# A change to a kernel

A Trainium2 kernel in Tile. Each change is traced through the code before it is run; then its result is given, and at the end why.

## The inputs

From the reference program:

~~~python
D_MODEL = 1024
BATCH = 1
SEQ = 512
DEPTH = 1
DEC_BATCH = 1
DEC_SEQ = 1024
PAST_LEN = 128
PLE_DIM = 256
SSD_WIDTH = 1024
SSD_HEAD_DIM = 64
SSD_HEADS = SSD_WIDTH // SSD_HEAD_DIM
SSD_GROUPS = 2
SSD_STATE = 128
SSD_CONV = 5
SSD_CHUNK = 128
XBC_WIDTH = SSD_WIDTH + 2 * SSD_GROUPS * SSD_STATE
HY_WIDTH = 1024
HY_GROUPS = 16
HY_SHORT = 3
HY_EMB = 33
HY_FILTER_HIDDEN = 64
HY_FAST_DECAY = 0.3
HY_SLOW_DECAY = 1.5
HY_DECAY_TARGET = 1e-2
MIX_WIDTH = SSD_WIDTH + HY_WIDTH
IN_COLS = SSD_WIDTH + XBC_WIDTH + 2 * SSD_HEADS + 3 * HY_WIDTH
FFN_HIDDEN = -(-8 * D_MODEL // (3 * 256)) * 256
EPS = 1e-6
kernel_name = "hymba_ssd_hyena_bidir_encoder"
~~~

The reference program's inputs, by name, type and shape:

~~~text
x_prompt: float32 [1, 512, 1024]
x_sample: float32 [1, 1024, 1024]
p_prompt: float32 [1, 1, 512, 256]
p_sample: float32 [1, 1, 1024, 256]
norm_mix_pre: float32 [1, 1024]
w_in: float32 [1, 1024, 5664]
ssd_conv_w: float32 [1, 5, 1536]
ssd_conv_b: float32 [1, 1536]
ssd_dt_bias: float32 [1, 2, 16]
ssd_a_log: float32 [1, 2, 16]
ssd_d: float32 [1, 16]
ssd_norm_w: float32 [1, 1024]
hy_conv_w: float32 [1, 3, 3072]
hy_conv_b: float32 [1, 3072]
hy_f_w1: float32 [1, 33, 64]
hy_f_b1: float32 [1, 64]
hy_f_w2: float32 [1, 64, 64]
hy_f_b2: float32 [1, 64]
hy_f_w3: float32 [1, 64, 64]
hy_f_b3: float32 [1, 64]
hy_f_w4: float32 [1, 64, 2048]
hy_f_freq: float32 [1, 64]
hy_bias: float32 [1, 1024]
hy_norm_w: float32 [1, 1024]
w_out: float32 [1, 2048, 1024]
norm_mix_post: float32 [1, 1024]
norm_ffn_pre: float32 [1, 1024]
w_gate: float32 [1, 1024, 2816]
w_up: float32 [1, 1024, 2816]
w_down: float32 [1, 2816, 1024]
norm_ffn_post: float32 [1, 1024]
ple_norm_pre: float32 [1, 1024]
w_ple_gate: float32 [1, 1024, 1024]
w_ple_proj: float32 [1, 256, 1024]
ple_norm_post: float32 [1, 1024]
~~~

## The kernel

This version passes the check below. Parts that the changes do not touch are left out, as marked.

~~~python
import functools
import math
from contextlib import ExitStack
import numpy as np
import concourse.bass as bass
import concourse.tile as tile
from concourse import mybir
from concourse.masks import make_identity
F32 = mybir.dt.float32
F32R = mybir.dt.float32r
BF16 = mybir.dt.bfloat16
AF = mybir.ActivationFunctionType
ALU = mybir.AluOpType
PSUM = bass.MemoryType.PSUM
D = 1024
LP, LS = 512, 1024
EPS = 1e-6
FFN = 2816
NF = FFN // 128
KAPPA = float(np.float32(math.sqrt(0.5)))
MAGIC = 12582912.0
TWO_PI = 2.0 * math.pi
# ... lines 23 to 25 left out
def shape_constants():
    out = {}
    for nm, L in (("p", LP), ("s", LS)):
        R = L // 128
# ... lines 30 to 34 left out
        cs = np.stack([np.cos(ang), np.sin(ang)], axis=2)
# ... lines 36 to 44 left out
        lo = math.log(1e-2) / 1.5
        hi = math.log(1e-2) / 0.3
# ... lines 47 to 54 left out
def urgent(f):
    @functools.wraps(f)
    def g(self, *a, **kw):
        with self.tc.high_priority():
            return f(self, *a, **kw)
    return g
class Seq:
    def __init__(self, nm, L, x, p, out):
        self.nm, self.L, self.x, self.p, self.out = nm, L, x, p, out
        self.R = L // 128
        self.nc = L // 128
        self.ng = L // 512
class Kern:
    def __init__(self, ctx, tc, ins, outs, cst):
        self.ctx, self.tc, self.nc, self.I, self.cst = ctx, tc, tc.nc, ins, cst
        self.P = Seq("p", LP, ins["x_prompt"][0], ins["p_prompt"][0, 0], outs[0][0])
        self.S = Seq("s", LS, ins["x_sample"][0], ins["p_sample"][0, 0], outs[1][0])
        self.n = 0
        for q in (self.P, self.S):
            d = lambda nm, shp: tc.dram_tile(shp, F32, name=f"{nm}_{q.nm}")
            L, R = q.L, q.R
# ... lines 76 to 87 left out
    def pool(self, name, bufs=1, side="left", **kw):
        return self.tc.tile_pool(name=name, bufs=bufs, side=side, **kw)
    def T(self, pool, shape, tag, dt=F32, bufs=None):
        self.n += 1
        if isinstance(pool, dict):
            pool, tag, bufs = pool[tag]
        kw = {} if bufs is None else {"bufs": bufs}
        return pool.tile(shape, dt, tag=tag, name=f"{tag}_{self.n}", **kw)
    def gps(self):
        return self.T(self.gpool, [128, 2, 512], "g")
    def stream(self, nm):
        self.apool, self.sp = self.pools[nm]
    def aps(self):
        return self.T(self.apool, [128, 512], "a")
    def setup(self):
        nc, I = self.nc, self.I
        cp = self.ctx.enter_context(self.pool("const"))
        self.wp = self.ctx.enter_context(self.pool("w", bufs=3))
        self.gpool = self.ctx.enter_context(self.pool("gps", bufs=2, space=PSUM))
        self.pools = {}
        for nm, n in (("m", 1), ("x", 3)):
            self.pools[nm] = (self.ctx.enter_context(self.pool("aps_" + nm, bufs=n, space=PSUM)),
                              self.ctx.enter_context(self.pool("small_" + nm, bufs=8)))
        self.stream("m")
        self.ident = self.T(cp, [128, 128], "ident")
        make_identity(nc, self.ident)
        self.nhalf = self.T(cp, [128, 32], "nhalf")
        nc.gpsimd.memset(self.nhalf, -0.5)
        self.tri = self.T(cp, [128, 3, 128], "tri")
        nc.sync.dma_start(self.tri, self.cst["tri"])
        def cols(tag, vecs):
            n = sum(v.shape[0] for v in vecs)
            st = self.T(cp, [128, 128], "cst_" + tag)
            nc.gpsimd.memset(st, 0.0)
            r = 0
            for v in vecs:
                k = v.shape[0]
                nc.scalar.dma_start(st[r:r + k, :], v)
                r += k
            ps = self.aps()
            nc.tensor.transpose(ps[:, 0:128], st, self.ident)
            t = self.T(cp, [128, 128], "cols_" + tag)
            nc.vector.tensor_copy(t, ps[:, 0:128])
            res, r = [], 0
            for v in vecs:
                k = v.shape[0]
                res.append(t[:, r:r + k])
                r += k
            assert n <= 128
            return res
        def ch(nm):
            return I[nm][0].rearrange("(k p) -> k p", p=128)
        (self.c_mixpre, self.c_ssdn, self.c_hyn, self.c_ffnpre, self.c_plepre, cw, cb) = cols(
            "a", [ch("norm_mix_pre"), ch("ssd_norm_w"), ch("hy_norm_w"), ch("norm_ffn_pre"),
                  ch("ple_norm_pre"), I["ssd_conv_w"][0].rearrange("w (k p) -> (w k) p", p=128),
                  ch("ssd_conv_b")])
        self.c_scw = cw.rearrange("p (w k) -> p w k", w=5)
        self.c_scb = cb
        hw, self.c_hcb = cols(
            "b", [I["hy_conv_w"][0].rearrange("w (k p) -> (w k) p", p=128), ch("hy_conv_b")])
        self.c_hcw = hw.rearrange("p (w k) -> p w k", w=3)
        def row(nm, src, n):
            t = self.T(cp, [128, n], nm)
            nc.scalar.dma_start(t, src.to_broadcast([128, n]))
            return t
        self.r_dtb = row("r_dtb", I["ssd_dt_bias"].rearrange("a d h -> a (d h)"), 32)
        alog = row("r_alog", I["ssd_a_log"].rearrange("a d h -> a (d h)"), 32)
        self.r_A = self.T(cp, [128, 32], "r_A")
        nc.scalar.activation(self.r_A, alog, AF.Exp)
        nc.vector.tensor_scalar(self.r_A, self.r_A, -1.0, None, ALU.mult)
        self.r_D = row("r_D", I["ssd_d"], 16)
        for q in (self.P, self.S):
            q.dt = self.T(cp, [128, q.nc, 32], "dt_" + q.nm)
    def load_w(self, src, a, b):
        nc = self.nc
        st = self.T(self.wp, [128, a, b], "wst")
        nc.sync.dma_start(st, src)
        hi = self.T(self.wp, [128, a, b], "whi", F32R)
        nc.scalar.activation(hi, st, AF.Copy)
        lo = self.T(self.wp, [128, a, b], "wlo", F32R)
        nc.gpsimd.tensor_tensor(out=lo, in0=st, in1=hi.bitcast(F32), op=ALU.subtract)
        return hi, lo
    def mm3(self, ps, l, r, first, last):
        nc = self.nc
        (lh, ll), (rh, rl) = l, r
        nc.tensor.matmul(ps, lh, rh, start=first, stop=False)
        nc.tensor.matmul(ps, lh, rl, start=False, stop=False)
        nc.tensor.matmul(ps, ll, rh, start=False, stop=last)
    def rstd(self, ss, n, w=1):
        nc = self.nc
        t = self.T(self.sp, [128, 16], "rs_t")
        nc.vector.tensor_scalar(t[:, :w], ss, 1.0 / n, EPS, ALU.mult, ALU.add)
        r = self.T(self.sp, [128, 16], "rs_r")
        nc.gpsimd.tensor_tensor(out=r[:, :w], in0=t[:, :w], in1=self.nhalf[:, :w], op=ALU.pow)
        return r[:, :w]
    def sumsq(self, pool, x):
        ss = self.T(self.sp, [128, 1], "ss")
        junk = self.T(pool, [128, x.shape[-1]], "junk", BF16, bufs=1)
        self.nc.scalar.activation(junk, x, AF.Square, accum_out=ss)
        return ss
    @urgent
    def norm_T(self, pool, xs, gain, uh, ul, off):
        nc = self.nc
        for x in xs:
            r = self.rstd(self.sumsq(pool, x), D)
            nc.vector.tensor_scalar(x, x, r, None, ALU.mult)
        for k in range(8):
            ps = self.aps()
            for j, x in enumerate(xs):
                nc.tensor.transpose(ps[:, j * 128:(j + 1) * 128], x[:, k * 128:(k + 1) * 128],
                                    self.ident)
            h = uh[:, k, off:off + 512]
            nc.scalar.activation(h, ps, AF.Copy, scale=gain[:, k:k + 1])
            nc.vector.scalar_tensor_tensor(ul[:, k, off:off + 512], ps, gain[:, k:k + 1],
                                           h.bitcast(F32), ALU.mult, ALU.subtract)
    @urgent
    def make_u(self, q, g, pool, upool):
        nc = self.nc
        uh = self.T(upool, [128, 8, 512], "uh", F32R)
        ul = self.T(upool, [128, 8, 512], "ul", F32R)
        xs = []
        for j in range(4):
            x = self.T(pool, [128, 1024], "tok" if j == 3 else "cv", bufs=2 if j == 3 else None)
            nc.sync.dma_start(x, q.x[g * 512 + j * 128:g * 512 + (j + 1) * 128, :])
            xs.append(x)
        self.norm_T(pool, xs, self.c_mixpre, uh, ul, 0)
        return uh, ul
    def win_T(self, q, u, c0, w=128):
        src = self.I["w_in"][0][:, c0:c0 + w].rearrange("(k p) m -> p k m", p=128)
        hi, lo = self.load_w(src, 8, w)
        ps = self.gps()
        for g in range(q.ng):
            uh, ul = u[g]
            for k in range(8):
                self.mm3(ps[:w, g, :], (hi[:, k, :], lo[:, k, :]), (uh[:, k], ul[:, k]),
                         k == 0, k == 7)
        return ps.rearrange("p a b -> p (a b)")[:w, :q.L]
    def conv(self, q, ps, out, wcol, bcol, width):
        nc = self.nc
        L, c = q.L, width // 2
        nc.scalar.activation(out, ps, AF.Identity, scale=wcol(c), bias=bcol)
        for w in range(width):
            d = w - c
            if d == 0:
                continue
            a, b = max(0, -d), L - max(0, d)
            nc.vector.scalar_tensor_tensor(out[:, a:b], ps[:, a + d:b + d], wcol(w), out[:, a:b],
                                           ALU.mult, ALU.add)
    def to_tokens(self, q, pool, srcs, dst, view):
        nc = self.nc
        n = len(srcs)
        t = self.T(pool, [128, n, 128], "tok", bufs=2)
        for i in range(0, n, 4):
            ps = self.aps()
            for j in range(4):
                nc.tensor.transpose(ps[:, j * 128:(j + 1) * 128], srcs[i + j], self.ident)
            nc.scalar.activation(t[:, i:i + 4, :], ps.rearrange("p (a b) -> p a b", a=4), AF.Copy)
        nc.scalar.dma_start(dst, t)
    def project(self, q, pool, u):
        nc, I = self.nc, self.I
        L = q.L
        def xbc(i):
            ps = self.win_T(q, u, 1024 + i * 128)
            c = self.T(pool, [128, L], "cv")
            self.conv(q, ps, c, lambda w: self.c_scw[:, w, i:i + 1], self.c_scb[:, i:i + 1], 5)
            nc.scalar.activation(c, c, AF.Silu)
            return c
        def chunks(c):
            return [c[:, j * 128:(j + 1) * 128] for j in range(q.nc)]
        for i in range(8, 12):
            c = xbc(i)
            if i < 10:
                nc.scalar.dma_start(q.bt[i - 8], c)
                self.to_tokens(q, pool, chunks(c), q.bk.rearrange("(c p) n -> p c n", p=128)[
                    :, :, (i - 8) * 128:(i - 7) * 128], None)
            else:
                nc.scalar.dma_start(q.ct[i - 10], c)
        ps = self.win_T(q, u, 2560, 32)
        dr = self.T(pool, [32, L], "tok", bufs=2)
        nc.scalar.activation(dr, ps, AF.Copy)
        ps = self.aps()
        for c in range(q.nc):
            nc.tensor.transpose(ps[:, c * 32:(c + 1) * 32], dr[:, c * 128:(c + 1) * 128], self.ident[0:32, 0:32])
        nc.vector.tensor_copy(q.dt, ps[:, :q.nc * 32].rearrange("p (c h) -> p c h", c=q.nc))
        for i in range(8):
            c = xbc(i)
            self.to_tokens(q, pool, chunks(c), q.xs.rearrange("(c p) n -> p c n", p=128)[
                :, :, i * 128:(i + 1) * 128], None)
        for i in range(4):
            ws = [self.load_w(I["w_in"][0][kh * 512:(kh + 1) * 512, i * 256:(i + 1) * 256].rearrange(
                "(k p) m -> p k m", p=128), 4, 256) for kh in range(2)]
            for b in range(q.nc // 4):
                pz = self.gps().rearrange("p a b -> p (a b)").rearrange("p (c n) -> p c n", c=4)
                for t in range(4):
                    s = slice(t * 128, (t + 1) * 128)
                    uh, ul = u[b]
                    for k in range(8):
                        hi, lo = ws[k // 4]
                        self.mm3(pz[:, t, :], (uh[:, k, s], ul[:, k, s]),
                                 (hi[:, k % 4, :], lo[:, k % 4, :]), k == 0, k == 7)
                zt = self.T(pool, [128, 4, 256], "tok", bufs=2)
                nc.scalar.activation(zt, pz, AF.Silu)
                nc.scalar.dma_start(q.z.rearrange("(c p) n -> p c n", p=128)[
                    :, b * 4:(b + 1) * 4, i * 256:(i + 1) * 256], zt)
    def project_hy(self, q, pool, u):
        nc = self.nc
        L, R = q.L, q.R
        for i in range(8):
            tl = []
            for part in (1, 2, 0):
                j = part * 8 + i
                ps = self.win_T(q, u, 2592 + j * 128)
                c = self.T(pool, [128, L], "cv")
                self.conv(q, ps, c, lambda w: self.c_hcw[:, w, j:j + 1], self.c_hcb[:, j:j + 1], 3)
                tl.append(c)
            x1, v, x0 = tl
            nc.gpsimd.tensor_tensor(out=x1, in0=x1, in1=v, op=ALU.mult)
            for src, dst in ((x1, q.g), (x0, q.x0)):
                sv = src.rearrange("p (m r) -> p r m", r=R)
                self.to_tokens(q, pool, [sv[:, r, :] for r in range(R)],
                               dst.rearrange("r m c -> m r c")[:, :, i * 128:(i + 1) * 128], None)
    def ssd(self, q):
        nc = self.nc
        C = q.nc
        with self.pool("ssdk_" + q.nm, side="right") as kp:
            with self.pool("ssdp_" + q.nm, side="right") as pp:
                prep = self.ssd_prep(q, kp, pp)
            with self.pool("ssd_" + q.nm, side="right") as sp:
                self.ssd_main(q, sp, *prep)
    def ssd_prep(self, q, kp, sp):
        nc = self.nc
        C = q.nc
        def dtile(tag, pool=None):
            return self.T(pool or sp, [128, C, 32], tag)
        def bc(r):
            return r.rearrange("p (o h) -> p o h", o=1).to_broadcast([128, C, 32])
# ... lines 324 to 369 left out
        nc.vector.tensor_tensor(out=dbf, in0=acs[:, :, 16:32], in1=acs[:, :, 0:16], op=ALU.subtract)
        nc.vector.tensor_scalar(nb, acs[:, :, 16:32], -1.0, None, ALU.mult)
        return dt, ea, et, wd, dbf, nb
    def ssd_main(self, q, sp, dt, ea, et, wd, dbf, nb):
        nc = self.nc
        C = q.nc
        if True:
            def hb(t):
                return t.rearrange("p (h o) -> p h o", o=1).to_broadcast([128, 8, 64])
            def h3(t):
                return t.rearrange("p (h e) -> p h e", h=8)
            def load(c, g, names):
                r = slice(c * 128, (c + 1) * 128)
                src = {"x": (q.xs[r, g * 512:(g + 1) * 512], 512), "z": (q.z[r, g * 512:(g + 1) * 512], 512),
                       "bk": (q.bk[r, g * 128:(g + 1) * 128], 128), "bt": (q.bt[g][:, r], 128),
                       "ct": (q.ct[g][:, r], 128)}
                res = []
                for nm in names:
                    s, w = src[nm]
                    t = self.T(sp, [128, w], "l" + nm, bufs=3 if nm in ("x", "ct", "bk") else 2)
                    nc.sync.dma_start(t, s)
                    res.append(t)
                return res
            def state(prev, nxt, x, bk, c, g, d):
                hs = slice(d * 16 + g * 8, d * 16 + g * 8 + 8)
                xw = self.T(sp, [128, 512], "xw", bufs=2)
                nc.gpsimd.tensor_tensor(out=h3(xw), in0=h3(x), in1=hb(wd[:, c, hs]), op=ALU.mult)
                ps = self.aps()
                nc.tensor.matmul(ps, bk, xw, start=True, stop=True)
                if prev is None:
                    nc.scalar.activation(nxt, ps, AF.Copy)
                else:
                    nc.vector.tensor_tensor(out=h3(nxt), in0=h3(prev), in1=hb(et[:, c, hs]), op=ALU.mult)
                    nc.vector.tensor_tensor(out=nxt, in0=nxt, in1=ps, op=ALU.add)
            def stage_a(c, g):
                rw = self.T(sp, [128, 2, 8, 128], "rw")
                for d in range(2):
                    nc.sync.dma_start(
                        rw[:, d], q.rows[d, c:c + 1, g * 8:(g + 1) * 8, :].to_broadcast([128, 8, 128]))
                xt, zt, bk, bt, ct = load(c, g, ("x", "z", "bk", "bt", "ct"))
                ps = self.aps()
                nc.tensor.matmul(ps[:, 0:128], bt, ct, start=True, stop=True)
                su, sl = self.T(sp, [128, 128], "su", bufs=2), self.T(sp, [128, 128], "sl", bufs=2)
                nc.vector.tensor_tensor(out=su, in0=ps[:, 0:128], in1=self.tri[:, 0, :], op=ALU.mult)
                nc.vector.tensor_tensor(out=sl, in0=ps[:, 0:128], in1=self.tri[:, 1, :], op=ALU.mult)
                E = self.T(sp, [128, 8, 128], "E", bufs=2)
                W = self.T(sp, [128, 8, 128], "W")
# ... lines 417 to 425 left out
                return xt, zt, bk, ct, E
            def stage_b(c, g, pb, pf, xt, zt, bk, ct, M):
                py = self.aps()
                for h in range(8):
                    nc.tensor.matmul(py[:, h * 64:(h + 1) * 64], M[:, h], xt[:, h * 64:(h + 1) * 64],
                                     start=True, stop=True)
                y = self.T(sp, [128, 512], "y", bufs=2)
                nc.gpsimd.tensor_tensor(out=h3(y), in0=h3(xt),
                                        in1=hb(self.r_D[:, g * 8:(g + 1) * 8]), op=ALU.mult)
                nc.vector.tensor_tensor(out=y, in0=y, in1=py, op=ALU.add)
                nf = None
                if c < C - 1:
                    nf = self.T(sp, [128, 512], "pf", bufs=2)
                    state(pf, nf, xt, bk, c, g, 0)
                for d, prev in ((0, pf), (1, pb[:, c, :] if c < C - 1 else None)):
                    if prev is None:
                        continue
                    po = self.aps()
                    nc.tensor.matmul(po, ct, prev, start=True, stop=True)
                    yo = self.T(sp, [128, 512], "yo")
                    hs = slice(d * 16 + g * 8, d * 16 + g * 8 + 8)
                    nc.vector.tensor_tensor(out=h3(yo), in0=h3(po), in1=hb(ea[:, c, hs]), op=ALU.mult)
                    nc.vector.tensor_tensor(out=y, in0=y, in1=yo, op=ALU.add)
                nc.vector.tensor_tensor(out=y, in0=y, in1=zt, op=ALU.mult)
                r = self.rstd(self.sumsq(sp, y), 512)
                nc.vector.tensor_scalar(y, y, r, None, ALU.mult)
                return nf, y
            def stage_c(c, g, y):
                pt = self.aps()
                mt = self.T(sp, [128, 4, 128], "mt", bufs=2)
                for j in range(4):
                    nc.tensor.transpose(pt[:, j * 128:(j + 1) * 128], y[:, j * 128:(j + 1) * 128], self.ident)
                for j in range(4):
                    k = g * 4 + j
                    nc.scalar.activation(mt[:, j], pt[:, j * 128:(j + 1) * 128], AF.Copy,
                                         scale=self.c_ssdn[:, k:k + 1])
                nc.scalar.dma_start(q.mix[g * 4:(g + 1) * 4, :, c * 128:(c + 1) * 128].rearrange(
                    "k p t -> p k t"), mt)
            units = [(c, g) for g in range(2) for c in range(C)]
            ready, done = {}, {}
            pb = pf = None
            for i in range(len(units) + 2):
                if i < len(units):
                    c, g = units[i]
                    ready[i] = stage_a(c, g)
                if 0 <= i - 1 < len(units):
                    c, g = units[i - 1]
                    if c == 0:
                        pf = None
                        pb = self.T(sp, [128, C, 512], "pb")
                        for cc in range(C - 1, 0, -1):
                            xt, bk = load(cc, g, ("x", "bk"))
                            state(None if cc == C - 1 else pb[:, cc, :], pb[:, cc - 1, :], xt, bk, cc, g, 1)
                    pf, done[i - 1] = stage_b(c, g, pb, pf, *ready.pop(i - 1))
                if 0 <= i - 2:
                    stage_c(*units[i - 2], done.pop(i - 2))
    def fwd(self, q, sp, fw, sig, out, need):
        nc = self.nc
        R = q.R
        V = nc.vector
        def tt(o, a, b, op):
            V.tensor_tensor(out=o, in0=a, in1=b, op=op)
        banks = {}
        def base(r0):
            ps = self.aps().rearrange("p (r c n) -> p r c n", r=2, c=2)
            for r in range(2):
                for c in range(2):
                    nc.tensor.matmul(ps[:, r, c], fw[:, r0 + r, c], sig[:, r0 + r], start=True, stop=True)
            return ps
        if R == 8:
            h4 = self.T(sp, [128, 4, 2, 128], "b4")
            for i in range(2):
                nc.scalar.activation(h4[:, 2 * i:2 * i + 2], base(4 + 2 * i), AF.Copy)
            sm = self.T(sp, [128, 2, 4, 2, 128], "b8", bufs=self.b8)
            for i in range(2):
# ... lines 501 to 504 left out
            X = sm[:, 0]
# ... lines 506 to 529 left out
            def comb(o, a, b, sgn):
                if ph == 0:
                    tt(o, a, b, ALU.add if sgn > 0 else ALU.subtract)
                else:
                    V.scalar_tensor_tensor(o, b, sgn * KAPPA, a, ALU.mult, ALU.add)
# ... lines 535 to 546 left out
    def inv(self, q, sp, Y):
        nc = self.nc
        R = q.R
        V = nc.vector
        def tt(o, a, b, op):
            V.tensor_tensor(out=o, in0=a, in1=b, op=op)
# ... lines 553 to 557 left out
        X = sm[:, 0]
        X8 = X.rearrange("p s c n -> p (s c) n")
        p0, p1, m0, n = (pm[:, 0, i] for i in range(4))
# ... lines 561 to 566 left out
        p0, p1, m0, n = (pm[:, 1, i] for i in range(4))
# ... lines 568 to 578 left out
        of = out.rearrange("p r c n -> p r (c n)")
# ... lines 580 to 585 left out
    def filt(self, q):
        nc, I = self.nc, self.I
        L, R = q.L, q.R
        with self.pool("filt_" + q.nm, bufs=1, side="right") as sp:
            with self.pool("filtm_" + q.nm, bufs=1, side="right") as mp:
                H, w4, br, fw = self.filt_mlp(q, sp, mp)
            with self.pool("filtw_" + q.nm, bufs=2, side="right") as wk:
                self.b8 = 2
                self.filt_spec(q, sp, wk, H, w4, br, fw)
    def filt_mlp(self, q, sp, mp):
        nc, I = self.nc, self.I
        L, R = q.L, q.R
        if True:
# ... lines 599 to 620 left out
            H = self.T(sp, [128, L], "H")
# ... lines 622 to 643 left out
    def filt_spec(self, q, sp, wk, H, w4, br, fw):
        nc = self.nc
        L, R = q.L, q.R
        if True:
            for b in range(8):
                cb = slice(b * 128, (b + 1) * 128)
                wn = self.T(sp, [128, R, 128], "wn", bufs=2)
                nc.sync.dma_start(wn, self.cst["win_" + q.nm][:, :, cb])
                Ks = self.T(sp, [128, R, 2, 128], "Ks")
                for i, need in enumerate(("cos", "sin")):
                    sg = self.T(sp, [128, R, 128], "sg")
                    for r0 in range(0, R, 4):
                        ps = self.aps().rearrange("p (r n) -> p r n", r=4)
                        for r in range(4):
                            rr = r0 + r
                            nc.tensor.matmul(ps[:, r], H[:, rr * 128:(rr + 1) * 128], w4[:, i, cb],
                                             start=True, stop=True)
                        nc.vector.tensor_tensor(out=sg[:, r0:r0 + 4], in0=ps, in1=wn[:, r0:r0 + 4], op=ALU.mult)
                    if i == 0:
                        nc.vector.tensor_tensor(out=sg[0:1, 0], in0=sg[0:1, 0], in1=br[:, cb], op=ALU.add)
                    self.fwd(q, wk, fw, sg, Ks, need)
                nc.gpsimd.dma_start(q.K[b], Ks.rearrange("p r c n -> p (r c n)"))
    def longconv(self, q):
        nc = self.nc
        L, R = q.L, q.R
        with self.pool("fft_" + q.nm, bufs=1, side="right") as base, \
                self.pool("fftw_" + q.nm, bufs=4, side="right") as sp:
            self.b8 = 4
            fw = self.T(base, [128, R, 2, 128], "fw")
            iv = self.T(base, [128, R, 2, 128], "iv")
            nc.sync.dma_start(fw, self.cst["fwd_" + q.nm])
            nc.sync.dma_start(iv, self.cst["inv_" + q.nm])
            def stage_f(b):
                gt = self.T(sp, [128, R, 128], "b4")
                nc.sync.dma_start(gt, q.g.rearrange("r m c -> m r c")[:, :, b * 128:(b + 1) * 128])
                return self.fwd(q, sp, fw, gt, None, "both")
            def stage_g(b, U):
                K = self.T(sp, [128, R, 2, 128], "K", bufs=1)
                nc.sync.dma_start(K.rearrange("p r c n -> p (r c n)"), q.K[b])
                V = self.T(sp, [128, R, 2, 128], "b8", bufs=self.b8)
                nc.gpsimd.tensor_tensor(out=V, in0=U, in1=K[:, :, ::-1], op=ALU.mult)
                nc.vector.tensor_tensor(out=K, in0=U, in1=K, op=ALU.mult)
                nc.vector.tensor_tensor(out=K[:, :, 0], in0=K[:, :, 0], in1=K[:, :, 1], op=ALU.subtract)
                nc.gpsimd.tensor_tensor(out=K[:, :, 1], in0=V[:, :, 0], in1=V[:, :, 1], op=ALU.add)
                X = self.inv(q, sp, K)
                x0 = self.T(sp, [128, R, 128], "b4")
                nc.sync.dma_start(x0, q.x0.rearrange("r m c -> m r c")[:, :, b * 128:(b + 1) * 128])
                for r0 in range(0, R, 4):
                    ps = self.aps().rearrange("p (r n) -> p r n", r=4)
                    for r in range(4):
                        for c in range(2):
                            nc.tensor.matmul(ps[:, r], iv[:, r0 + r, c], X[:, r0 + r, c],
                                             start=c == 0, stop=c == 1)
                    nc.vector.tensor_tensor(out=x0[:, r0:r0 + 4], in0=ps, in1=x0[:, r0:r0 + 4], op=ALU.mult)
                sq = self.T(sp, [128, R * 2, 64], "b4")
                y2 = x0.rearrange("p r (a e) -> p (r a) e", a=2)
                nc.scalar.activation(sq, y2, AF.Square)
                ss = self.T(self.sp, [128, 16], "hss")
                nc.vector.tensor_reduce(ss[:, :R * 2], sq, mybir.AxisListType.X, ALU.add)
                rs = self.rstd(ss[:, :R * 2], 64, R * 2)
                nc.vector.tensor_tensor(out=y2, in0=y2, in1=rs.rearrange("p (a o) -> p a o", o=1).to_broadcast(
                    [128, R * 2, 64]), op=ALU.mult)
                return x0
            def stage_h(b, y):
                mt = self.T(sp, [128, L], "b4")
                mv = mt.rearrange("p (m r) -> p r m", r=R)
                for r0 in range(0, R, 4):
                    ps = self.aps()
                    for r in range(4):
                        nc.tensor.transpose(ps[:, r * 128:(r + 1) * 128], y[:, r0 + r], self.ident)
                    nc.scalar.activation(mv[:, r0:r0 + 4], ps.rearrange("p (r n) -> p r n", r=4), AF.Copy,
                                         scale=self.c_hyn[:, b:b + 1])
                nc.scalar.dma_start(q.mix[8 + b], mt)
            U, Y = {}, {}
            for i in range(10):
                if i < 8:
                    U[i] = stage_f(i)
                if 0 <= i - 1 < 8:
                    Y[i - 1] = stage_g(i - 1, U.pop(i - 1))
                if i >= 2:
                    stage_h(i - 2, Y.pop(i - 2))
    def tok_gemm(self, lh, ll, nk, wsrc, krow0, evac):
        for nch in range(2):
            cs = slice(nch * 512, (nch + 1) * 512)
            pss = [self.gps(), self.gps()]
            for k0 in range(0, nk, 2):
                kn = min(2, nk - k0)
                hi, lo = self.load_w(wsrc[krow0 + k0 * 128:krow0 + (k0 + kn) * 128, cs].rearrange(
                    "(k p) n -> p k n", p=128), kn, 512)
                for k in range(kn):
                    kk = k0 + k
                    for t in range(4):
                        s = slice(t * 128, (t + 1) * 128)
                        self.mm3(pss[t // 2][:, t % 2], (lh[:, kk, s], ll[:, kk, s]), (hi[:, k], lo[:, k]),
                                 kk == 0, kk == nk - 1)
            for t in range(4):
                evac(nch, t, pss[t // 2][:, t % 2])
    @urgent
    def post(self, pool, acc, row, res, t0, dst):
        nc = self.nc
        rw = self.T(pool, [128, 1024], "row", bufs=1)
        nc.sync.dma_start(rw, self.I[row].to_broadcast([128, 1024]))
        for t in range(4):
            a = acc[:, t]
            r = self.rstd(self.sumsq(pool, a), D)
            rt = self.T(pool, [128, 1024], "t4", bufs=3)
            nc.sync.dma_start(rt, res[t0 + t * 128:t0 + (t + 1) * 128, :])
            nc.vector.scalar_tensor_tensor(a, a, r, rw, ALU.mult, ALU.mult)
            nc.vector.tensor_tensor(out=a, in0=a, in1=rt, op=ALU.add)
            nc.gpsimd.dma_start(dst[t0 + t * 128:t0 + (t + 1) * 128, :], a)
    def outproj(self, q, g, pool, acc, half, slot):
        nc = self.nc
        ts = slice(g * 512, (g + 1) * 512)
        mh = self.T(pool, [128, 8, 512], "uh" + slot, F32R)
        ml = self.T(pool, [128, 8, 512], "ul" + slot, F32R)
        for k in range(8):
            st = self.T(pool, [128, 512], "mst")
            nc.sync.dma_start(st, q.mix[half * 8 + k][:, ts])
            nc.scalar.activation(mh[:, k], st, AF.Copy)
            nc.vector.tensor_tensor(out=ml[:, k], in0=st, in1=mh[:, k].bitcast(F32), op=ALU.subtract)
        def evac(nch, t, ps):
            a = acc[:, t, nch * 512:(nch + 1) * 512]
            if half == 0:
                nc.scalar.activation(a, ps, AF.Copy)
            else:
                nc.vector.tensor_tensor(out=a, in0=a, in1=ps, op=ALU.add)
        self.tok_gemm(mh, ml, 8, self.I["w_out"][0], half * 1024, evac)
        if half == 1:
            self.post(pool, acc, "norm_mix_post", q.x, g * 512, q.h1)
    def new_acc(self, pool):
        return self.T(pool, [128, 4, 1024], "acc")
    def prep(self, pool, acc, gain, slot):
        uh = self.T(pool, [128, 8, 512], "uh" + slot, F32R)
        ul = self.T(pool, [128, 8, 512], "ul" + slot, F32R)
        self.norm_T(pool, [acc[:, t] for t in range(4)], gain, uh, ul, 0)
        return uh, ul
    def ffn(self, q, g, pool, u):
        nc, I = self.nc, self.I
        uh, ul = u
        acc2 = self.new_acc(pool)
        m0 = 0
        for si, cnt in enumerate((5, 5, 4, 4, 4)):
            hh = self.T(pool, [128, 5, 512], "hh", F32R, bufs=1)
            hl = self.T(pool, [128, 5, 512], "hl", F32R, bufs=1)
            for j in range(cnt):
                cs = slice((m0 + j) * 128, (m0 + j + 1) * 128)
                ps = self.gps()
                for i, w in enumerate((I["w_gate"][0], I["w_up"][0])):
                    hi, lo = self.load_w(w[:, cs].rearrange("(k p) m -> p k m", p=128), 8, 128)
                    for k in range(8):
                        self.mm3(ps[:, i], (hi[:, k], lo[:, k]), (uh[:, k], ul[:, k]), k == 0, k == 7)
                t = self.T(pool, [128, 512], "mst")
                nc.scalar.activation(t, ps[:, 0], AF.Silu)
                nc.vector.tensor_tensor(out=t, in0=t, in1=ps[:, 1], op=ALU.mult)
                nc.scalar.activation(hh[:, j], t, AF.Copy)
                nc.vector.tensor_tensor(out=hl[:, j], in0=t, in1=hh[:, j].bitcast(F32), op=ALU.subtract)
            def evac(nch, t, ps):
                a = acc2[:, t, nch * 512:(nch + 1) * 512]
                if si == 0:
                    nc.scalar.activation(a, ps, AF.Copy)
                else:
                    nc.vector.tensor_tensor(out=a, in0=a, in1=ps, op=ALU.add)
            self.tok_gemm(hh, hl, cnt, I["w_down"][0], m0 * 128, evac)
            m0 += cnt
        self.post(pool, acc2, "norm_ffn_post", q.h1, g * 512, q.h2)
    def ple_prep(self, q, g, pool, slot):
        acc = self.new_acc(pool)
        for t in range(4):
            self.nc.sync.dma_start(acc[:, t], q.h2[g * 512 + t * 128:g * 512 + (t + 1) * 128, :])
        return self.prep(pool, acc, self.c_plepre, slot)
    def ple(self, q, g, pool, u):
        nc, I = self.nc, self.I
        uh, ul = u
        ph = self.T(pool, [128, 2, 512], "hh", F32R, bufs=1)
        pl = self.T(pool, [128, 2, 512], "hl", F32R, bufs=1)
        pts = self.T(pool, [128, 4, 256], "t4", bufs=3)
        nc.sync.dma_start(pts, q.p[g * 512:(g + 1) * 512, :].rearrange("(t p) k -> p t k", p=128))
        for k in range(2):
            ps = self.aps()
            for t in range(4):
                nc.tensor.transpose(ps[:, t * 128:(t + 1) * 128], pts[:, t, k * 128:(k + 1) * 128], self.ident)
            nc.scalar.activation(ph[:, k], ps, AF.Copy)
            nc.vector.tensor_tensor(out=pl[:, k], in0=ps, in1=ph[:, k].bitcast(F32), op=ALU.subtract)
        ga = self.new_acc(pool)
        def ev_gate(nch, t, ps):
            nc.scalar.activation(ga[:, t, nch * 512:(nch + 1) * 512], ps, AF.Sigmoid)
        def ev_proj(nch, t, ps):
            a = ga[:, t, nch * 512:(nch + 1) * 512]
            nc.vector.tensor_tensor(out=a, in0=a, in1=ps, op=ALU.mult)
        self.tok_gemm(uh, ul, 8, I["w_ple_gate"][0], 0, ev_gate)
        self.tok_gemm(ph, pl, 2, I["w_ple_proj"][0], 0, ev_proj)
        return ga
    def ple_post(self, q, g, pool, ga):
        self.post(pool, ga, "ple_norm_post", q.h2, g * 512, q.out)
    def build(self):
        self.setup()
        P, S = self.P, self.S
        with self.pool("u", bufs=2) as up, self.pool("pj", bufs=3) as pj:
            up0 = self.make_u(P, 0, pj, up)
            self.stream("x")
            self.filt(P)
            self.filt(S)
            self.stream("m")
            self.project(P, pj, [up0])
            self.stream("x")
            self.ssd(P)
            self.stream("m")
            us0 = self.make_u(S, 0, pj, up)
            self.project_hy(P, pj, [up0])
            self.stream("x")
            self.longconv(P)
            self.stream("m")
            us = [us0, self.make_u(S, 1, pj, up)]
            self.project(S, pj, us)
            self.stream("x")
            self.ssd(S)
            self.stream("m")
            self.project_hy(S, pj, us)
            self.stream("x")
            self.longconv(S)
            self.stream("m")
        with self.pool("tail_p") as tp:
            pl = {t: (tp, t, n) for t, n in (("acc", 1), ("mst", 2), ("t4", 2), ("row", 1), ("junk", 1),
                                             ("hh", 1), ("hl", 1))}
            pl["uhA"] = pl["uhB"] = (tp, "uh", 1)
            pl["ulA"] = pl["ulB"] = (tp, "ul", 1)
            acc = self.new_acc(pl)
            self.outproj(P, 0, pl, acc, 0, "A")
            self.outproj(P, 0, pl, acc, 1, "A")
            self.ffn(P, 0, pl, self.prep(pl, acc, self.c_ffnpre, "A"))
        with self.pool("ts_u", side="right") as tu, self.pool("ts_h") as th, self.pool("ts_a") as ta, \
                self.pool("ts_t") as tt:
            pl = {t: (p, t, n) for p, t, n in ((ta, "acc", 3), (tu, "mst", 3), (tt, "t4", 3), (tt, "row", 1),
                                               (tt, "junk", 1), (th, "hh", 1), (th, "hl", 1), (tu, "uhA", 1),
                                               (tu, "ulA", 1), (tu, "uhB", 1), (tu, "ulB", 1))}
            a0, a1 = self.new_acc(pl), self.new_acc(pl)
            self.outproj(S, 0, pl, a0, 0, "A")
            self.outproj(S, 1, pl, a1, 0, "B")
            self.outproj(S, 0, pl, a0, 1, "A")
            u0 = self.prep(pl, a0, self.c_ffnpre, "B")
            self.outproj(S, 1, pl, a1, 1, "A")
            u1 = self.prep(pl, a1, self.c_ffnpre, "A")
            self.ffn(S, 0, pl, u0)
            u3p = self.ple_prep(P, 0, pl, "B")
            self.ffn(S, 1, pl, u1)
            u30 = self.ple_prep(S, 0, pl, "A")
            ga = self.ple(P, 0, pl, u3p)
            u31 = self.ple_prep(S, 1, pl, "B")
            self.ple_post(P, 0, pl, ga)
            ga = self.ple(S, 0, pl, u30)
            self.ple_post(S, 0, pl, ga)
            ga = self.ple(S, 1, pl, u31)
            self.ple_post(S, 1, pl, ga)
_INS = ["x_prompt", "x_sample", "p_prompt", "p_sample", "norm_mix_pre", "w_in", "ssd_conv_w", "ssd_conv_b",
# ... lines 898 to 901 left out
_OUTS = [((1, LP, D), "float32"), ((1, LS, D), "float32")]
def kernel(**inputs):
# ... lines 904 to 907 left out
    for name in _INS:
        a = np.ascontiguousarray(inputs[name])
        arrays[f"in_{name}"] = a
        ins[name] = nc.dram_tensor(f"in_{name}", a.shape, mybir.dt.from_np(a.dtype), kind="ExternalInput").ap()
    for name, a in shape_constants().items():
        a = np.ascontiguousarray(a)
        arrays[f"cst_{name}"] = a
        cst[name] = nc.dram_tensor(f"cst_{name}", a.shape, mybir.dt.from_np(a.dtype), kind="ExternalInput").ap()
    for i, (shape, dtype) in enumerate(_OUTS):
        outs.append(nc.dram_tensor(f"out_{i}", shape, mybir.dt.from_np(np.dtype(dtype)), kind="ExternalOutput").ap())
# ... lines 918 to 922 left out
~~~

## The check

Each version is built for the chip and then run in the instruction-level simulator with its race detector on. The run must end, and the outputs must be finite and agree with the reference within bounds. A version can fail by a data race, a semaphore race, a deadlock, NaN or inf, wrong values, a read of memory that it has not written, or a refusal by the build. The simulator fills memory that was never written with NaN and refuses most reads of bytes that still belong to an earlier tile. Tile gives a tile its slot at its first write; tiles of one tag take their slots in the order in which the code first writes them, while other ready work may be reordered; a deadlock over slots is found when the kernel is built. The race detector takes semaphore waits and drains, with what follows from them, as order. Queue order serves between TensorE's matmuls and transposes, except in the row-tile case below; on another engine it does not order a compute instruction's write after an earlier compute instruction's read, whatever the distance. It also counts as data races, when nothing orders them, two engines on one PSUM bank and 32-partition quadrant, reads included; two matmuls from different row tiles of one tiling mode into one bank and quadrant; and two Pool instructions in which different Q7 cores both read or both write the same 16 partitions, the cores being counted from each operand's start partition. A wait on an engine's compute instruction covers its earlier compute instructions. Most reads of SBUF or PSUM bytes last written under another tensor's name are refused, padding included.

## Change 1, to the kernel above

~~~diff
--- before.py
+++ after.py
@@ -107,7 +107,7 @@
         self.pools = {}
         for nm, n in (("m", 1), ("x", 3)):
             self.pools[nm] = (self.ctx.enter_context(self.pool("aps_" + nm, bufs=n, space=PSUM)),
-                              self.ctx.enter_context(self.pool("small_" + nm, bufs=8)))
+                              self.ctx.enter_context(self.pool("small_" + nm, bufs=6)))
         self.stream("m")
         self.ident = self.T(cp, [128, 128], "ident")
         make_identity(nc, self.ident)
@@ -192,7 +192,9 @@
             r = self.rstd(self.sumsq(pool, x), D)
             nc.vector.tensor_scalar(x, x, r, None, ALU.mult)
         for k in range(8):
-            ps = self.aps()
+            if k % 2 == 0:
+                pair = self.gps()
+            ps = pair[:, k % 2]
             for j, x in enumerate(xs):
                 nc.tensor.transpose(ps[:, j * 128:(j + 1) * 128], x[:, k * 128:(k + 1) * 128],
                                     self.ident)
@@ -207,14 +209,15 @@
         ul = self.T(upool, [128, 8, 512], "ul", F32R)
         xs = []
         for j in range(4):
-            x = self.T(pool, [128, 1024], "tok" if j == 3 else "cv", bufs=2 if j == 3 else None)
+            x = self.T(pool, [128, 1024], "cv")
             nc.sync.dma_start(x, q.x[g * 512 + j * 128:g * 512 + (j + 1) * 128, :])
             xs.append(x)
         self.norm_T(pool, xs, self.c_mixpre, uh, ul, 0)
         return uh, ul
-    def win_T(self, q, u, c0, w=128):
-        src = self.I["w_in"][0][:, c0:c0 + w].rearrange("(k p) m -> p k m", p=128)
-        hi, lo = self.load_w(src, 8, w)
+    def load_win(self, c0, w=128):
+        return self.load_w(self.I["w_in"][0][:, c0:c0 + w].rearrange("(k p) m -> p k m", p=128), 8, w)
+    def win_T(self, q, u, c0, w=128, pre=None):
+        hi, lo = pre or self.load_win(c0, w)
         ps = self.gps()
         for g in range(q.ng):
             uh, ul = u[g]
@@ -243,11 +246,30 @@
                 nc.tensor.transpose(ps[:, j * 128:(j + 1) * 128], srcs[i + j], self.ident)
             nc.scalar.activation(t[:, i:i + 4, :], ps.rearrange("p (a b) -> p a b", a=4), AF.Copy)
         nc.scalar.dma_start(dst, t)
-    def project(self, q, pool, u):
+    def project_z(self, q, pool, u, blocks):
+        nc, I = self.nc, self.I
+        for i in range(4):
+            ws = [self.load_w(I["w_in"][0][kh * 512:(kh + 1) * 512, i * 256:(i + 1) * 256].rearrange(
+                "(k p) m -> p k m", p=128), 4, 256) for kh in range(2)]
+            for b in blocks:
+                pz = self.gps().rearrange("p a b -> p (a b)").rearrange("p (c n) -> p c n", c=4)
+                uh, ul = u[b]
+                for t in range(4):
+                    s = slice(t * 128, (t + 1) * 128)
+                    for k in range(8):
+                        hi, lo = ws[k // 4]
+                        self.mm3(pz[:, t, :], (uh[:, k, s], ul[:, k, s]),
+                                 (hi[:, k % 4, :], lo[:, k % 4, :]), k == 0, k == 7)
+                zt = self.T(pool, [128, 4, 256], "tok", bufs=2)
+                nc.scalar.activation(zt, pz, AF.Silu)
+                nc.scalar.dma_start(q.z.rearrange("(c p) n -> p c n", p=128)[
+                    :, b * 4:(b + 1) * 4, i * 256:(i + 1) * 256], zt)
+    def project(self, q, pool, u, pre=()):
         nc, I = self.nc, self.I
         L = q.L
+        pre = list(pre)
         def xbc(i):
-            ps = self.win_T(q, u, 1024 + i * 128)
+            ps = self.win_T(q, u, 1024 + i * 128, pre=pre.pop(0) if pre else None)
             c = self.T(pool, [128, L], "cv")
             self.conv(q, ps, c, lambda w: self.c_scw[:, w, i:i + 1], self.c_scb[:, i:i + 1], 5)
             nc.scalar.activation(c, c, AF.Silu)
@@ -273,22 +295,6 @@
             c = xbc(i)
             self.to_tokens(q, pool, chunks(c), q.xs.rearrange("(c p) n -> p c n", p=128)[
                 :, :, i * 128:(i + 1) * 128], None)
-        for i in range(4):
-            ws = [self.load_w(I["w_in"][0][kh * 512:(kh + 1) * 512, i * 256:(i + 1) * 256].rearrange(
-                "(k p) m -> p k m", p=128), 4, 256) for kh in range(2)]
-            for b in range(q.nc // 4):
-                pz = self.gps().rearrange("p a b -> p (a b)").rearrange("p (c n) -> p c n", c=4)
-                for t in range(4):
-                    s = slice(t * 128, (t + 1) * 128)
-                    uh, ul = u[b]
-                    for k in range(8):
-                        hi, lo = ws[k // 4]
-                        self.mm3(pz[:, t, :], (uh[:, k, s], ul[:, k, s]),
-                                 (hi[:, k % 4, :], lo[:, k % 4, :]), k == 0, k == 7)
-                zt = self.T(pool, [128, 4, 256], "tok", bufs=2)
-                nc.scalar.activation(zt, pz, AF.Silu)
-                nc.scalar.dma_start(q.z.rearrange("(c p) n -> p c n", p=128)[
-                    :, b * 4:(b + 1) * 4, i * 256:(i + 1) * 256], zt)
     def project_hy(self, q, pool, u):
         nc = self.nc
         L, R = q.L, q.R
@@ -386,13 +392,16 @@
                 res = []
                 for nm in names:
                     s, w = src[nm]
-                    t = self.T(sp, [128, w], "l" + nm, bufs=3 if nm in ("x", "ct", "bk") else 2)
+                    t = self.T(sp, [128, w], "l" + nm, bufs=3 if nm in ("ct", "bk") else 2)
                     nc.sync.dma_start(t, s)
                     res.append(t)
                 return res
             def state(prev, nxt, x, bk, c, g, d):
                 hs = slice(d * 16 + g * 8, d * 16 + g * 8 + 8)
                 xw = self.T(sp, [128, 512], "xw", bufs=2)
+                if x is None:
+                    x = xw
+                    nc.sync.dma_start(x, q.xs[c * 128:(c + 1) * 128, g * 512:(g + 1) * 512])
                 nc.gpsimd.tensor_tensor(out=h3(xw), in0=h3(x), in1=hb(wd[:, c, hs]), op=ALU.mult)
                 ps = self.aps()
                 nc.tensor.matmul(ps, bk, xw, start=True, stop=True)
@@ -452,7 +461,7 @@
                 return nf, y
             def stage_c(c, g, y):
                 pt = self.aps()
-                mt = self.T(sp, [128, 4, 128], "mt", bufs=2)
+                mt = self.T(sp, [128, 4, 128], "mt")
                 for j in range(4):
                     nc.tensor.transpose(pt[:, j * 128:(j + 1) * 128], y[:, j * 128:(j + 1) * 128], self.ident)
                 for j in range(4):
@@ -474,8 +483,8 @@
                         pf = None
                         pb = self.T(sp, [128, C, 512], "pb")
                         for cc in range(C - 1, 0, -1):
-                            xt, bk = load(cc, g, ("x", "bk"))
-                            state(None if cc == C - 1 else pb[:, cc, :], pb[:, cc - 1, :], xt, bk, cc, g, 1)
+                            bk, = load(cc, g, ("bk",))
+                            state(None if cc == C - 1 else pb[:, cc, :], pb[:, cc - 1, :], None, bk, cc, g, 1)
                     pf, done[i - 1] = stage_b(c, g, pb, pf, *ready.pop(i - 1))
                 if 0 <= i - 2:
                     stage_c(*units[i - 2], done.pop(i - 2))
@@ -667,7 +676,7 @@
         nc = self.nc
         L, R = q.L, q.R
         with self.pool("fft_" + q.nm, bufs=1, side="right") as base, \
-                self.pool("fftw_" + q.nm, bufs=4, side="right") as sp:
+                self.pool("fftw_" + q.nm, bufs=3, side="right") as sp:
             self.b8 = 4
             fw = self.T(base, [128, R, 2, 128], "fw")
             iv = self.T(base, [128, R, 2, 128], "iv")
@@ -722,20 +731,26 @@
                     Y[i - 1] = stage_g(i - 1, U.pop(i - 1))
                 if i >= 2:
                     stage_h(i - 2, Y.pop(i - 2))
-    def tok_gemm(self, lh, ll, nk, wsrc, krow0, evac):
+    def tok_gemm(self, lh, ll, nk, wsrc, krow0, evac, last=False):
         for nch in range(2):
             cs = slice(nch * 512, (nch + 1) * 512)
             pss = [self.gps(), self.gps()]
+            units = []
             for k0 in range(0, nk, 2):
                 kn = min(2, nk - k0)
-                hi, lo = self.load_w(wsrc[krow0 + k0 * 128:krow0 + (k0 + kn) * 128, cs].rearrange(
-                    "(k p) n -> p k n", p=128), kn, 512)
-                for k in range(kn):
-                    kk = k0 + k
-                    for t in range(4):
-                        s = slice(t * 128, (t + 1) * 128)
-                        self.mm3(pss[t // 2][:, t % 2], (lh[:, kk, s], ll[:, kk, s]), (hi[:, k], lo[:, k]),
-                                 kk == 0, kk == nk - 1)
+                units.append((k0, kn) + self.load_w(wsrc[krow0 + k0 * 128:krow0 + (k0 + kn) * 128, cs].rearrange(
+                    "(k p) n -> p k n", p=128), kn, 512))
+                if last and nch == 1 and k0 + 4 >= nk:
+                    if k0 + 2 < nk:
+                        continue
+                for t in range(4):
+                    s = slice(t * 128, (t + 1) * 128)
+                    for u0, un, hi, lo in units:
+                        for k in range(un):
+                            kk = u0 + k
+                            self.mm3(pss[t // 2][:, t % 2], (lh[:, kk, s], ll[:, kk, s]), (hi[:, k], lo[:, k]),
+                                     kk == 0, kk == nk - 1)
+                units = []
             for t in range(4):
                 evac(nch, t, pss[t // 2][:, t % 2])
     @urgent
@@ -767,7 +782,7 @@
                 nc.scalar.activation(a, ps, AF.Copy)
             else:
                 nc.vector.tensor_tensor(out=a, in0=a, in1=ps, op=ALU.add)
-        self.tok_gemm(mh, ml, 8, self.I["w_out"][0], half * 1024, evac)
+        self.tok_gemm(mh, ml, 8, self.I["w_out"][0], half * 1024, evac, half == 1)
         if half == 1:
             self.post(pool, acc, "norm_mix_post", q.x, g * 512, q.h1)
     def new_acc(self, pool):
@@ -788,10 +803,12 @@
             for j in range(cnt):
                 cs = slice((m0 + j) * 128, (m0 + j + 1) * 128)
                 ps = self.gps()
-                for i, w in enumerate((I["w_gate"][0], I["w_up"][0])):
-                    hi, lo = self.load_w(w[:, cs].rearrange("(k p) m -> p k m", p=128), 8, 128)
-                    for k in range(8):
-                        self.mm3(ps[:, i], (hi[:, k], lo[:, k]), (uh[:, k], ul[:, k]), k == 0, k == 7)
+                ws = [self.load_w(w[:, cs].rearrange("(k p) m -> p k m", p=128), 8, 128)
+                      for w in (I["w_gate"][0], I["w_up"][0])]
+                for c in ((slice(0, 256), slice(256, 512)) if m0 + j == 0 else (slice(0, 512),)):
+                    for i, (hi, lo) in enumerate(ws):
+                        for k in range(8):
+                            self.mm3(ps[:, i, c], (hi[:, k], lo[:, k]), (uh[:, k, c], ul[:, k, c]), k == 0, k == 7)
                 t = self.T(pool, [128, 512], "mst")
                 nc.scalar.activation(t, ps[:, 0], AF.Silu)
                 nc.vector.tensor_tensor(out=t, in0=t, in1=ps[:, 1], op=ALU.mult)
@@ -803,7 +820,7 @@
                     nc.scalar.activation(a, ps, AF.Copy)
                 else:
                     nc.vector.tensor_tensor(out=a, in0=a, in1=ps, op=ALU.add)
-            self.tok_gemm(hh, hl, cnt, I["w_down"][0], m0 * 128, evac)
+            self.tok_gemm(hh, hl, cnt, I["w_down"][0], m0 * 128, evac, si == 4)
             m0 += cnt
         self.post(pool, acc2, "norm_ffn_post", q.h1, g * 512, q.h2)
     def ple_prep(self, q, g, pool, slot):
@@ -825,26 +842,30 @@
             nc.scalar.activation(ph[:, k], ps, AF.Copy)
             nc.vector.tensor_tensor(out=pl[:, k], in0=ps, in1=ph[:, k].bitcast(F32), op=ALU.subtract)
         ga = self.new_acc(pool)
+        def ev_proj(nch, t, ps):
+            nc.scalar.activation(ga[:, t, nch * 512:(nch + 1) * 512], ps, AF.Copy)
         def ev_gate(nch, t, ps):
-            nc.scalar.activation(ga[:, t, nch * 512:(nch + 1) * 512], ps, AF.Sigmoid)
-        def ev_proj(nch, t, ps):
             a = ga[:, t, nch * 512:(nch + 1) * 512]
-            nc.vector.tensor_tensor(out=a, in0=a, in1=ps, op=ALU.mult)
-        self.tok_gemm(uh, ul, 8, I["w_ple_gate"][0], 0, ev_gate)
+            sg = self.T(pool, [128, 512], "mst")
+            nc.scalar.activation(sg, ps, AF.Sigmoid)
+            nc.vector.tensor_tensor(out=a, in0=a, in1=sg, op=ALU.mult)
         self.tok_gemm(ph, pl, 2, I["w_ple_proj"][0], 0, ev_proj)
+        self.tok_gemm(uh, ul, 8, I["w_ple_gate"][0], 0, ev_gate, True)
         return ga
     def ple_post(self, q, g, pool, ga):
         self.post(pool, ga, "ple_norm_post", q.h2, g * 512, q.out)
     def build(self):
         self.setup()
         P, S = self.P, self.S
-        with self.pool("u", bufs=2) as up, self.pool("pj", bufs=3) as pj:
+        with self.pool("u", bufs=2) as up, self.pool("pj", bufs=4) as pj:
             up0 = self.make_u(P, 0, pj, up)
+            pre = [self.load_win(2048 + i * 128) for i in range(3)]
             self.stream("x")
             self.filt(P)
             self.filt(S)
             self.stream("m")
-            self.project(P, pj, [up0])
+            self.project(P, pj, [up0], pre)
+            self.project_z(P, pj, [up0], [0])
             self.stream("x")
             self.ssd(P)
             self.stream("m")
@@ -853,8 +874,10 @@
             self.stream("x")
             self.longconv(P)
             self.stream("m")
+            self.project_z(S, pj, [us0], [0])
             us = [us0, self.make_u(S, 1, pj, up)]
             self.project(S, pj, us)
+            self.project_z(S, pj, us, [1])
             self.stream("x")
             self.ssd(S)
             self.stream("m")
~~~

### Trace

1. The diff, hunk by hunk.
 - setup: pools small_m and small_x go from 8 to 6 slots per tag (tags ss, rs_t, rs_r, hss).
 - norm_T: transposes go to halves of a `gps` tile (two banks) instead of an `aps` tile.
 - make_u: all four x tiles use tag "cv" (pool pj).
 - load_win/win_T: a `pre` argument carries preloaded weights.
 - project_z is split from project, with a `blocks` list.
 - ssd_main: lx 3→2 slots, `xw` loaded by DMA and scaled in place when x is None, mt 2→1.
 - longconv: fftw bufs 4→3; the tag without explicit bufs ("b4") gets 3.
 - tok_gemm: t loop outside k, with a deferred last pair of units under `last`.
 - ffn: both weights loaded first; for the first column block, 256-wide column halves.
 - ple: proj first, then gate, with an "mst" temporary.
 - build: pj bufs 3→4; `pre` loads before filt; project_z calls.

2. make_u slots. "cv" now has pj's 4 slots, and four x tiles are live together through norm_T. 4 ≤ 4, so the loop gets its slots. In project_hy three cv tiles are live; fine. Tag width of cv: [128, L] with L=1024 is 4 KiB, and x is [128,1024] fp32, also 4 KiB.

3. norm_T in `gps`. k=0 takes pair A, k=1 its second bank, k=2 pair B; bufs=2. `ps = pair[:, k % 2]` is [128,512], one 2 KiB bank. ScalarE and VectorE read bank 0 while TensorE may write bank 1: different banks. ScalarE and VectorE both read the same bank, but the VectorE instruction reads `h`, written by ScalarE, so it waits for the ScalarE read. Could gps be held by something else at norm_T's time? In the tail, prep follows tok_gemm, whose pss are evacuated before prep in program order. The urgent priority could let norm_T go earlier, but first writes of a tag keep code order, so its pair waits for release of earlier gps tiles. Closed.

4. `pre` weights. wp has 3 slots for wst, whi, wlo. Three load_win calls fill all three; project's first three xbc (i=8,9,10 → c0 = 2048, 2176, 2304) pop them. `2048 + i*128` for i in 0..2 gives 2048, 2176, 2304: matches `1024 + 8*128 = 2048`. Between them filt runs; does it use load_w? Part of filt_mlp is left out, but printed filt_spec uses w4 handed in; a load_w there would wait on slots held by pre, but that is unseen. make_u loads no weights. The 4th call i=11: pre empty, `None`, loads in turn. Shape: w=128, 8×128 fp32 = 4 KiB, hi, lo F32R. `pre or self.load_win` with a tuple is truthy. The weights' users (project) come after filt in code; filt's PSUM uses the "x" pool. Closed.

5. project_z. P: blocks [0], called after project, still with up0. S: `project_z(S, pj, [us0], [0])` writes q.z rows of block 0; later [1] with us, u[1]. All of z (blocks 0, 1) is written before ssd(S). The tag "tok" order has no cycle: zt is written, then DMA'd. up pool: bufs 2 for uh. up0, us0, then make_u(S,1) takes up0's slot after project_hy(P). Good; project_z(S, us0) only reads us0.

6. Does each slot of "tok" still fit? make_u formerly also used tok; shapes there are unchanged at 4 KiB (n=8: 8×128×4). Fine.

7. ssd state with x None. `nc.sync.dma_start(x, q.xs[...])` is the first write of xw, [128,512] from a [128,512] row block. Then `gpsimd.tensor_tensor(out=h3(xw), in0=h3(x)...)` runs in place: same address per element, each read before its write. xs was written through DRAM tiles by project, tracked by Tile. TensorE then reads xw. Slots: 2, released by the matmul. In the pass, `load(cc, g, ("bk",))` returns a one-element list, unpacked by `bk, =`. Closed.

8. lx with 2 slots. Order of first writes: i=0: a(0) takes x0. i=1: a(1) takes x1, then stage_b(0) reads x0. The old code also loaded C-1 x tiles in between, needing the third slot. Now x0, x1 only; i=2: a(2) wants x2, needing x0's release after stage_b(0), which precedes in code. lz, lbt already 2. lbk has 3: a(0), a(1), then C-1 loads at cc through one remaining slot, each released by its state matmul; those matmuls depend only on wd, xw and bk. At g=1, i = C+1: units C and C+1 hold bk, third cycles. No cycle. E: bufs 2 as before.

9. mt with one slot (ssd pool bufs 1): stage_c writes mt, DMAs out; the next stage_c waits for that DMA. No other holder. Closed. small pools at 6: per-call temporaries; rstd result `r` in norm_T is consumed by the next instruction. In `post`, likewise. hss in stage_g likewise. Nothing holds more than one.

10. longconv "b4" at 3 slots, when did it need 4? In stage_f, gt plus, for R=8, h4 in fwd, both "b4". Stage_g: x0 and sq. Stage_h: mt. Y (x0) lives across one iteration. Steady iteration i, writes in order: gt(i), h4(i), [inv b4s left out], x0(i-1), sq(i-1), mt(i-2). Live at the start: Y(i-2)=x0(i-2), held until stage_h(i-2), last in the iteration. gt(i) takes a second, h4 a third; both are released by stage_f's work (U goes to b8, or is it b4?). x0(i-1) takes one, sq another, mt a third with x0(i-2) and x0(i-1) held: x0(i-2), x0(i-1), sq → mt waits for sq's release, which comes after the reduce. So 3 is enough for the printed writes. Whether fwd and inv hold another b4 tile is in lines left out; in filt_spec, filtw runs fwd with bufs=2, so fwd itself needs at most two b4 slots with sg held elsewhere. 11. longconv space and fwd for R=8: gt, h4 and Y together are three. Whether fwd needs one more b4 while gt is live lies in left-out lines; no printed line shows a fourth. The same goes for inv, where x0(i-2) alone is held beforehand.

12. tok_gemm, nk=8, last, nch=1. k0=0: 0+4<8, runs kk 0,1; k0=2: 6<8, runs kk 2,3; k0=4: 8≥8 and 6<8, `continue` with one unit held; k0=6: runs kk 4..7 per t. start at kk 0, stop at kk 7, each once per t. nk=4 (si=4): k0=0 defers, k0=2 runs all. nk=5 with last False: units of 2, 2, 1. At most two units are held out of 3 wp slots. Each t has its own bank `pss[t // 2][:, t % 2]`, so interleaving groups cannot clear each other's bits.

13. ffn, m0+j=0. Does the second half's start destroy the first? Order is c outer, then i, then k: bank i's columns 0:256 finish at k=7 before columns 256:512 start. The Trainium skill's PSUM page says a first_mm clears bits over the whole bank but not data, and the finished half gets no further matmul. Closed. Two weights held of three slots.

14. ple. ga's first write is now ev_proj's Copy, over all t and nch, before ev_gate's multiply of the same regions. `sg` uses "mst", present in the S dict with 3 slots; ple is only called with that dict. The local `pl` (lo half) does not shadow `pool`. Product is the same. The multiply reads sg in SBUF, so no PSUM bank is shared there. The acc order is unchanged in code.

15. Space. pj grows by one cv slot, 4 KiB per partition. During ssd, lx and mt give back 2 KiB each; during longconv at least b4's slot gives back 4 KiB for S. The small pools shrink as well. Filt gives back little beyond the small pools, yet its printed tiles (fw 8, wn 8, Ks 8, sg 4, H 4, b4 8, b8 16 KiB) are smaller than longconv's (fw, iv, K 24, b8 32, b4 12). The total cannot be formed from printed lines.

16. Weighing. The riskiest changes are b4 at three slots and the 256-column halves sharing a bank. The second is closed by the loop order; the first is satisfied by every printed write, with part of fwd and inv unseen. No fault was found, so the forecast is a pass, with a slot deadlock in longconv as the leading alternative.

Verdict before the run: it passes the check (chance of passing: 80 in 100).

### Result

The version passed the check.

## Why change 1 passed

A near version deadlocked:

~~~text
DeadlockException: Deadlock detected!
Tile lx_559_2990 (needed by I-2991, InstDMACopy from kernel.py::396) is waiting for a slot of tag 'lx' of pool 'ssd_p' (bufs=2); all of that tag's slots are held by lx_537_2884, lx_548_2938.
Tile lbk_564_3001 (needed by I-3002, InstDMACopy from kernel.py::396) is waiting for a slot of tag 'lbk' of pool 'ssd_p' (bufs=3); all of that tag's slots are held by lbk_539_2888, lbk_550_2942, lbk_560_2992.
Tile lz_584_3056 (needed by I-3057, InstDMACopy from kernel.py::396) is waiting for a slot of tag 'lz' of pool 'ssd_p' (bufs=2); all of that tag's slots are held by lz_538_2886, lz_549_2940.
[cut]
~~~

From that version to this one:

~~~diff
--- before.py
+++ after.py
@@ -400,4 +400,7 @@
                 hs = slice(d * 16 + g * 8, d * 16 + g * 8 + 8)
                 xw = self.T(sp, [128, 512], "xw", bufs=2)
+                if x is None:
+                    x = xw
+                    nc.sync.dma_start(x, q.xs[c * 128:(c + 1) * 128, g * 512:(g + 1) * 512])
                 nc.gpsimd.tensor_tensor(out=h3(xw), in0=h3(x), in1=hb(wd[:, c, hs]), op=ALU.mult)
                 ps = self.aps()
@@ -481,6 +484,6 @@
                         pb = self.T(sp, [128, C, 512], "pb")
                         for cc in range(C - 1, 0, -1):
-                            xt, bk = load(cc, g, ("x", "bk"))
-                            state(None if cc == C - 1 else pb[:, cc, :], pb[:, cc - 1, :], xt, bk, cc, g, 1)
+                            bk, = load(cc, g, ("bk",))
+                            state(None if cc == C - 1 else pb[:, cc, :], pb[:, cc - 1, :], None, bk, cc, g, 1)
                     pf, done[i - 1] = stage_b(c, g, pb, pf, *ready.pop(i - 1))
                 if 0 <= i - 2:
~~~

The tightest place is "lx", cut to two slots. `stage_a` for units 0 and 1 fills both, and unit 0's x is last read in `stage_b`, written after the `pb` loop.

The near version's `load(cc, g, ("x", "bk"))` asked there for a third lx. Its message shows lx_559 waiting on lx_537 and lx_548, which are likely units 0 and 1. Freeing unit 0's x needs the `py` matmul. Its `aps` tile comes after the state tiles of the same tag, and their matmuls need `xw`, made from lx_559. That closes the cycle. lbk_564 (held by lbk_539, lbk_550, lbk_560) and lz_584 likely queue behind it.

In this version `nc.sync.dma_start(x, q.xs[...])` loads into `xw`, and `bk, = load(cc, g, ("bk",))` asks for no lx. An `xw` slot is freed by its own state matmul, and bk cycles through its third slot. The next lx belongs to unit 2 and waits only for `stage_b` of unit 0, earlier in the code.

The deciding rule, that tiles of one tag are first written in code order, is stated with the check. The message shows the held slots.

On a chip. No chip run of this version is shown, and a pass in the simulator leaves that open.

The trace in hindsight. Step 8 decided it: it saw that the passing kernel's third lx slot served the `pb` loop and that the new loop takes none, though it never drew the cycle through `py`. One claim there is false: "those matmuls depend only on wd, xw and bk". Each also needs a slot for `ps = self.aps()`, one of three. The loop stays clear since those tiles come first in order and are freed by the copy or add after them.

Steps 10 and 11 (b4 at three slots) and step 15 (space) rested on left-out lines in `fwd`, `inv` and `filt_mlp`; the pass settles that both build. Step 4's doubt about weight loads in `filt` is settled likewise. Step 16 ranked b4 and the column halves as riskiest, while the near run failed at lx.

To carry over. When a tag's slots are cut in a software-pipelined loop, count the tiles held by units already started plus those that a nested loop holds at once before the holders' last readers. Follow those readers through tags shared with the nested loop, here `aps`.
